# Two-layer block: FFN, attention plus recurrence, gated delta rule, gated embeddings

A Trainium2 kernel in Tile, and a series of changes to it. Each change is traced through the code, then its result is given.

The kernel runs two layers; each has a feed-forward part, a mixer, a second feed-forward part and a gated embedding step, and `resid_ln` follows a feed-forward part with a residual and layer norm. Every weight product that goes through `mm3` is three matmuls on high and low halves, accumulated in one of eight PSUM banks that `bank` and `ps` hand out and `psfree` returns. Generators enlisted by `spawn` yield operations that `tick` issues to the ScalarE, VectorE, GpSimd and TensorE between matmuls, by a model of engine time; the real ordering comes from tracked accesses to tiles and slots. In layer 1 `gdn` handles one head over four chunks of 128 tokens. It inverts a unit triangular matrix by 2-, 4-, 8-, 16- and 32-wide diagonal blocks, using the `CLEV` masks, then by 64- and 128-wide steps, and then runs the chunk recurrence.

## The inputs

The reference program's inputs, by name, type and shape:

~~~text
x: float32 [1, 512, 1024]
p: float32 [2, 1, 512, 256]
ffn1_wg: float32 [2, 1024, 2816]
ffn1_wu: float32 [2, 1024, 2816]
ffn1_wd: float32 [2, 2816, 1024]
ffn2_wg: float32 [2, 1024, 2816]
ffn2_wu: float32 [2, 1024, 2816]
ffn2_wd: float32 [2, 2816, 1024]
ln_g: float32 [2, 3, 1024]
ln_b: float32 [2, 3, 1024]
ple_wg: float32 [2, 1024, 1024]
ple_bg: float32 [2, 1024]
ple_wp: float32 [2, 256, 1024]
ab_w_in: float32 [1, 1024, 1792]
a_sinks: float32 [1, 8]
b_conv_w: float32 [1, 4, 512]
b_conv_b: float32 [1, 512]
b_wa: float32 [1, 8, 64, 64]
b_ba: float32 [1, 512]
b_wx: float32 [1, 8, 64, 64]
b_bx: float32 [1, 512]
b_lam: float32 [1, 512]
ab_w_out: float32 [1, 1024, 1024]
c_w_in: float32 [1, 1024, 4112]
c_conv_w: float32 [1, 4, 3072]
c_a_log: float32 [1, 8]
c_dt_bias: float32 [1, 8]
c_norm_g: float32 [1, 128]
c_w_out: float32 [1, 1024, 1024]
~~~

## The kernel

This version passes the check below. Parts that the changes do not touch are left out, as marked.

~~~python
import numpy as np
import concourse.bass as bass
import concourse.bacc as bacc
import concourse.tile as tile
from concourse import mybir
from concourse.bass_utils import run_bass_kernel_spmd
F32 = mybir.dt.float32
F32R = mybir.dt.float32r
AF = mybir.ActivationFunctionType
ALU = mybir.AluOpType
AX = mybir.AxisListType
P = 128
T = 512
D = 1024
DFF = 2816
KD = D // P
MF = DFF // P
NB = T // P
FULL = slice(0, T)
HALVES = (slice(0, T // 2), slice(T // 2, T))
NSLOT = 8
HSLOT = 4
NRAW = 3
NTILES = 4 * 3 * KD * MF + 2 * (KD + 2) * KD + (14 + 8) * KD + 8 + (32 + 8) * KD
NUNITS = -(-NTILES // NSLOT)
ALPHA = float((2.0 * 2) ** 0.25)
LN_EPS = 1e-5
NORM_EPS = 1e-6
VCOLS = {}
def _vec_layout():
    n = 0
    for name, w in (("ln_g", 48), ("ln_b", 48), ("ple_bg", 16), ("b_conv_w", 16), ("b_conv_b", 4),
                    ("b_ba", 4), ("b_bx", 4), ("b_lam", 4), ("c_conv_w", 96), ("c_norm_g", 1),
                    ("a_sinks", 8), ("c_a_log", 8), ("c_dt_bias", 8)):
        VCOLS[name] = (n, w)
        n += w
    return n
NV = _vec_layout()
CID, CONE, CTRI, CMASK, CIC, CLEV = 0, 128, 256, 384, 512, 544
LEVELS = (1, 2, 4, 8, 16)
NCONST = CLEV + 32 * len(LEVELS)
NEG = -1e30
class Op:
    __slots__ = ("eng", "name", "a", "kw", "out", "ins")
    def __init__(self, eng, name, a, kw):
        self.eng, self.name, self.a, self.kw = eng, name, a, kw
        aps = [x for x in a if isinstance(x, bass.AP)]
        self.out = aps[0]
        self.ins = aps[1:] + [x for n, x in kw.items() if n != "accum_out" and isinstance(x, bass.AP)]
def cells(ap):
    name = ap.tensor.name
    dims = list(ap.ap)
    c0 = ap.offset % dims[0][0]
    c1 = c0 + sum((n - 1) * st for st, n in dims[1:])
    return [(name, c) for c in range(c0 // P, c1 // P + 1)]
class Eng:
    SETS = {AF.Silu: 1, AF.Exp: 2, AF.Gelu_apprx_tanh: 4, AF.Abs_reciprocal_sqrt: 8, AF.Sqrt: 16, AF.Tanh: 7, AF.Abs: 2}
    LAT = 0.13
    def __init__(self, e, kind, k):
        self.e, self.kind, self.k, self.t, self.set = e, kind, k, 0.0, 0
        self.l = Later(self)
    def __getattr__(self, name):
        return lambda *a, **kw: self.issue(Op(self, name, a, kw))
# ... lines 64 to 76 left out
    def at(self, op):
        ready = self.k.ready
        return max([ready.get(c, 0.0) for x in op.ins for c in cells(x)] + [0.0])
# ... lines 80 to 113 left out
    def __init__(self, eng):
        self.eng = eng
    def __getattr__(self, name):
        return lambda *a, **kw: Op(self.eng, name, a, kw)
class Kern:
    def __init__(self, tc, a, order):
# ... lines 120 to 126 left out
        self.ndma = self.nsplit = 0
        self.ahead = 6
        self.gens = []
        self.ticking = False
        self.banks = [0.0] * 8
    def name(self, s):
        self.cnt += 1
        return f"{s}{self.cnt}"
    def tl(self):
        return self.big.tile([P, T], F32, tag="T", name=self.name("t"))
    def quarters(self):
        t = self.tl()
        return [t[:, c * P:(c + 1) * P] for c in range(4)]
    def tiny(self, n=8):
        if n <= 8:
            return self.tpool.tile([P, 8], F32, tag="y", name=self.name("y"))[:, 0:n]
        return self.t32pool.tile([P, 32], F32, tag="y32", name=self.name("y"))[:, 0:n]
    def st32(self):
        return self.spool.tile([P, 32], F32, name=self.name("s"))
    def ps(self):
        self.until(lambda: self.banks)
        return self.take_bank()
    def take_bank(self):
        t = self.banks.pop(0)
        p_ = self.psp.tile([P, T], F32, tag="ps", name=self.name("ps"))
        self.avail[p_.tensor.name] = t
        return p_
    def bank(self, keep=2):
        while len(self.banks) <= keep:
            yield None
        return self.take_bank()
    def psfree(self, eng):
        self.banks.append(eng.t + 0.1)
    def col(self, name, i, n=1):
        c = VCOLS[name][0] + i
        return self.vec[:, c:c + n]
    def due_at(self, op, lag=0.4):
        ops = op if isinstance(op, list) else [op]
        eng = ops[0].eng
        t = max(eng.at(o) for o in ops)
        if eng is self.PE:
            return t + PELAG
        if t <= eng.t + 0.2:
            t = 0.0
        return max(t - 0.1, eng.t - lag)
    def tick(self):
        if self.ticking:
            return False
        self.ticking = True
        moved = False
        for g in list(self.gens):
            n = 0
            while n < 12:
                n += 1
                op = g[1]
                if op is not None:
                    if self.due_at(op) > self.PE.t:
                        break
                    for o in op if isinstance(op, list) else [op]:
                        o.eng.issue(o)
                    moved = True
# ... lines 188 to 196 left out
        return moved
    def spawn(self, gen, prio=3):
        return self.enlist([gen, None, prio])
    def enlist(self, g):
        n = sum(1 for o in self.gens if o[2] <= g[2])
        self.gens.insert(n, g)
        return g
    def until(self, cond):
        n, t0 = 0, self.PE.t
        while not cond():
            if not self.tick():
                at = [self.due_at(g[1]) for g in self.gens if g[1] is not None]
                self.PE.t = max(self.PE.t + 0.02, min(at) if at else 0.0)
            n += 1
            assert n < 100000
        if DEBUG and self.PE.t > t0 + 0.5:
            import sys
            fr = sys._getframe(2)
            print(f"held at {t0:.1f} for {self.PE.t - t0:.1f} by {fr.f_code.co_name}:{fr.f_lineno}")
    def settle(self, *aps):
        at = max([self.ready.get(c, 0.0) for x in aps for c in cells(x)] + [0.0])
        while at > self.PE.t + 0.05:
            if not self.tick():
                nxt = [self.due_at(g[1]) for g in self.gens if g[1] is not None]
                self.PE.t = max(self.PE.t + 0.02, min([at] + nxt))
    def dma_unit(self, v):
        t = self.wraw.tile([P, NSLOT * P], F32, tag="wraw", name=self.name("wr"))
        self.nc.sync.dma_start(t, self.a["w"][v])
        self.raw[v] = t
        self.landing(t, 3.5)
# ... lines 227 to 257 left out
    def mm3(self, out, w, xh, xl, start, stop):
        wh, wl = w
        xh, xl = xh.bitcast(F32R), xl.bitcast(F32R)
        self.settle(wh, wl, xh)
        self.PE.matmul(out, wl, xh, start=start, stop=False)
        self.tick()
        self.PE.matmul(out, wh, xh, start=False, stop=False)
        self.tick()
        self.PE.matmul(out, wh, xl, start=False, stop=stop)
        self.tick()
    def landing(self, t, after=3.0):
        at = self.PE.t + after
        for c in cells(t):
            self.ready[c] = at
    def split(self, src):
        xh, xl = self.tl(), self.tl()
        yield self.S.l.copy(xh.bitcast(F32R), src)
        yield self.V.l.tensor_tensor(xl.bitcast(F32R), src, xh, ALU.subtract)
        return xh, xl
    def transposes(self, out, src, n=NB):
        return [self.PE.l.transpose(out[:, c * P:(c + 1) * P], src[:, c * P:(c + 1) * P], self.ident) for c in range(n)]
    def group(self, descs, x, nk=KD, halves=False):
        ps = [self.ps() for _ in descs]
        ws = {}
        for cs in (HALVES if halves else (FULL,)):
            for k in range(nk):
                xh, xl = x(k, cs)
                for m, (p_, d) in enumerate(zip(ps, descs)):
                    if (k, m) not in ws:
                        ws[k, m] = self.w(d(k))
                    self.mm3(p_[:, cs], ws[k, m], xh[:, cs], xl[:, cs], k == 0, k == nk - 1)
                    if not halves:
                        del ws[k, m]
        return ps
    def mtile(self, desc, x, nk=KD):
        p_ = self.ps()
        for k in range(nk):
            xh, xl = x(k, FULL)
            self.mm3(p_, self.w(desc(k)), xh, xl, k == 0, k == nk - 1)
        return p_
    def x(self, k, cs):
        half = 0 if cs.stop == T // 2 else 1
        self.until(lambda: self.napply[half] > k)
        return self.xh[k], self.xl[k]
    def h(self, k, cs):
        self.until(lambda: self.hs[k] is not None)
        return self.hs[k]
    def y(self, k, cs):
        self.until(lambda: self.ys[k] is not None)
        return self.ys[k]
    def ffn(self, i, n, l):
        wg, wu, wd = f"ffn{n}_wg", f"ffn{n}_wu", f"ffn{n}_wd"
        self.hs = [None] * MF
        self.ahead = 4
        def evac(j, pg, pu):
            t = self.tl()
            yield self.S.l.activation(t, pg, AF.Silu)
            self.psfree(self.S)
            yield self.V.l.tensor_tensor(t, t, pu, ALU.mult)
            self.psfree(self.V)
            self.hs[j] = yield from self.split(t)
        for g in range(MF // 2):
            descs = []
            for j in (2 * g, 2 * g + 1):
                descs.append(lambda k, j=j: (wg, i, k, j))
                descs.append(lambda k, j=j: (wu, i, k, j))
            ps = self.group(descs, self.x, halves=g == 0 and n == 2)
            for j in range(2):
                self.spawn(evac(2 * g + j, ps[2 * j], ps[2 * j + 1]), 1)
        self.resid_ln(i, l, 0.5, lambda m: (lambda k: (wd, i, k, m)), self.h, MF, 0, 1)
    def resid_ln(self, i, l, fac, desc, y, nk, ngroup, nhalf):
        S, V, G, PE = self.S, self.V, self.G, self.PE
        self.__dict__.pop("x", None)
        xf = self.xf
        st = {"taken": [0, 0], "c": False}
        V.tensor_scalar(xf[0], xf[0], ALPHA, None, ALU.mult)
        def first(p_):
            yield V.l.scalar_tensor_tensor(xf[0], p_, fac, xf[0], ALU.mult, ALU.add)
            self.psfree(V)
            hi, lo = yield from self.split(xf[0])
            pc = yield from self.bank(0)
            yield [PE.l.matmul(pc, self.ones128, hi.bitcast(F32R), start=True, stop=False),
                   PE.l.matmul(pc, self.ones128, lo.bitcast(F32R), start=False, stop=True)]
            yield V.l.tensor_tensor(xf[0], xf[0], pc, ALU.subtract)
            st["q"], st["s"] = self.tl(), self.tl()
            for m in range(1, KD):
                yield V.l.scalar_tensor_tensor(xf[m], xf[m], ALPHA, pc, ALU.mult, ALU.subtract)
            self.psfree(V)
            yield S.l.activation(st["q"], xf[0], AF.Square)
            st["c"] = True
        def take(m, p_, cs, free, add):
            while not st["c"]:
                yield None
            yield V.l.scalar_tensor_tensor(xf[m][:, cs], p_[:, cs], fac, xf[m][:, cs], ALU.mult, ALU.add)
            if free:
                self.psfree(V)
            sq = self.tl()
            yield S.l.activation(sq[:, cs], xf[m][:, cs], AF.Square)
            a, s, q = xf[m][:, cs], st["s"][:, cs], st["q"][:, cs]
            yield add.l.tensor_tensor(s, xf[0][:, cs] if m == 1 else s, a, ALU.add)
            yield add.l.tensor_tensor(q, q, sq[:, cs], ALU.add)
            for half in range(2):
                if cs == FULL or cs == HALVES[half]:
                    st["taken"][half] += 1
        if ngroup:
            ps = self.group([desc(m) for m in range(ngroup)], y, nk)
        else:
            ps = [self.mtile(desc(0), y, nk)]
        for m, p_ in enumerate(ps):
            self.spawn(first(p_) if m == 0 else take(m, p_, FULL, True, G), 1)
        for m in range(max(ngroup, 1), KD - nhalf):
            if m == KD - nhalf - 2 or nk == KD:
                self.ahead = 12 if nk == MF else 14
            self.spawn(take(m, self.mtile(desc(m), y, nk), FULL, True, G), 1)
        S.activation(self.tiny(1), self.epsln, AF.Abs_reciprocal_sqrt)
        ms = range(KD - nhalf, KD)
        ps = {m: self.ps() for m in ms}
        ws = {}
        self.xh, self.xl = [None] * KD, [None] * KD
        self.napply = [0, 0]
        st["p"] = [self.ps() for _ in range(2)]
        for half, cs in enumerate(HALVES):
            for m in ms:
                for k in range(nk):
                    if half == 0:
                        ws[m, k] = self.w(desc(m)(k))
                    yh, yl = y(k, cs)
                    self.mm3(ps[m][:, cs], ws[m, k], yh[:, cs], yl[:, cs], k == 0, k == nk - 1)
                self.spawn(take(m, ps[m], cs, half == 1, V), 1)
            self.spawn(self.tail(i, l, half, cs, st), 1)
        self.ahead = 6
    def tail(self, i, l, half, cs, st):
        S, V, PE = self.S.l, self.V.l, self.PE.l
# ... lines 391 to 394 left out
        for p_, a in ((p1, st["s"][:, cs]), (p2, st["q"][:, cs])):
            t = self.tl()
            hi, lo = t[:, 0:n].bitcast(F32R), t[:, n:T].bitcast(F32R)
            yield S.copy(hi, a)
            yield V.tensor_tensor(lo, a, t[:, 0:n], ALU.subtract)
            yield [PE.matmul(p_, self.ones1024, hi, start=True, stop=False),
                   PE.matmul(p_, self.ones1024, lo, start=False, stop=True)]
        c, d = self.tl(), self.tl()
        msq, w = c[:, 0:n], c[:, n:T]
        A, mA = d[:, 0:n], d[:, n:T]
        yield S.activation(msq, p1, AF.Square)
        yield V.tensor_tensor(w, p2, msq, ALU.subtract)
        yield S.activation(A, w, AF.Abs_reciprocal_sqrt, bias=self.epsln)
        yield S.activation(msq, A, AF.Square)
        yield V.scalar_tensor_tensor(msq, w, LN_EPS, msq, ALU.add, ALU.mult)
        yield V.scalar_tensor_tensor(A, msq, 3.0, A, ALU.subtract, ALU.mult)
        yield V.tensor_tensor(mA, p1, A, ALU.mult)
        if half:
            self.psfree(self.V)
            self.psfree(self.V)
        self.spawn(self.apply(i, l, half, cs, A, mA), 2)
    def apply(self, i, l, half, cs, A, mA):
        S, V = self.S.l, self.V.l
# ... lines 418 to 421 left out
        for r in range(KD + 2):
            if r < KD:
                cc = (i * 3 + l) * KD + r
                us[r] = self.tl()
                yield S.activation(us[r][:, n:T], mA, AF.Identity, bias=self.col("ln_b", cc), scale=self.lgp[:, cc:cc + 1])
                yield V.scalar_tensor_tensor(us[r][:, 0:n], self.xf[r][:, cs], self.lgm[:, cc:cc + 1], A, ALU.mult, ALU.mult)
            if 0 <= r - 1 < KD:
                k = r - 1
                u = us.pop(k)
                yield V.tensor_tensor(self.xf[k][:, cs], u[:, 0:n], u[:, n:T], ALU.add)
                if half == 0:
                    self.xh[k], self.xl[k] = self.tl(), self.tl()
                yield S.copy(self.xh[k][:, cs].bitcast(F32R), self.xf[k][:, cs])
            if r >= 2:
                k = r - 2
                yield V.tensor_tensor(self.xl[k][:, cs].bitcast(F32R), self.xf[k][:, cs], self.xh[k][:, cs], ALU.subtract)
                self.napply[half] = k + 1
    def load_p(self, i):
        self.p = [None, None]
        raw = []
        for k in range(2):
            t = self.tl()
            self.nc.sync.dma_start(t, self.a["p"][i, k])
            self.landing(t, 6.0)
            raw.append(t)
        for k in range(2):
            self.p[k] = yield from self.split(raw[k])
    def ple(self, i):
        S, V = self.S.l, self.V.l
        last = i == 1
        new = [None] * KD
        def px(k, cs):
            self.until(lambda: self.p[k] is not None)
            return self.p[k]
        def evac(m, p_, pp):
            t = self.tl()
            yield S.activation(t, p_, AF.Tanh, bias=self.hbg[:, i * KD + m:i * KD + m + 1], scale=0.5)
            self.psfree(self.S)
            yield V.scalar_tensor_tensor(t, t, 1.0, pp, ALU.add, ALU.mult)
            self.psfree(self.V)
            yield V.scalar_tensor_tensor(self.xf[m], t, 0.5, self.xf[m], ALU.mult, ALU.add)
            if last:
                self.nc.sync.dma_start(self.a["out"][m], self.xf[m])
            else:
                new[m] = yield from self.split(self.xf[m])
        self.spawn(self.load_p(i), 2)
        first = self.group([lambda k, m=m: ("ple_wg", i, k, m) for m in range(4)], self.x, halves=True)
        for m in range(KD):
            p_ = first[m] if m < 4 else self.mtile(lambda k: ("ple_wg", i, k, m), self.x)
            pp = self.mtile(lambda k: ("ple_wp", i, k, m), px, 2)
            self.spawn(evac(m, p_, pp), 1)
        if last:
            self.until(lambda: not self.gens)
            return
        def x(k, cs):
            self.until(lambda: new[k] is not None)
            return new[k]
        self.x = x
    def softplus(self, x, n):
        S, V = self.S.l, self.V.l
        e, s, s2, p_, o = (self.tiny(n) for _ in range(5))
        yield S.activation(e, x, AF.Abs)
        yield S.activation(e, e, AF.Exp, scale=-1.0)
        yield V.tensor_scalar(s2, e, 2.0, None, ALU.add)
        yield V.reciprocal(s2, s2)
        yield V.tensor_tensor(s, e, s2, ALU.mult)
        yield V.tensor_tensor(s2, s, s, ALU.mult)
        yield V.tensor_scalar(p_, s2, 1.0 / 17, None, ALU.mult)
        for k in range(7, 0, -1):
            yield V.scalar_tensor_tensor(p_, p_, 1.0 / (2 * k + 1), s2, ALU.add, ALU.mult)
        yield V.scalar_tensor_tensor(p_, p_, 1.0, s, ALU.add, ALU.mult)
        yield V.tensor_scalar(o, x, 0.0, None, ALU.max)
        yield V.scalar_tensor_tensor(o, p_, 2.0, o, ALU.mult, ALU.add)
        return o
    def mixer_ab(self):
        S, V = self.S.l, self.V.l
# ... lines 498 to 509 left out
        def evac(m, p_):
            kind, j = m
            t = self.tl()
            yield S.copy(t, p_)
            self.psfree(self.S)
            if kind == "k":
                self.kt = t
            elif kind == "v":
                pv = yield from self.bank()
                yield self.transposes(pv, t)
                o = self.tl()
                yield S.copy(o, pv)
                self.psfree(self.S)
                self.vtok = o
            elif kind == "q":
                self.on[j] = self.tl()
                self.done[j] = 0
                for hh in range(2):
                    self.spawn(self.attn(j, hh, t))
                while self.done[j] < 2:
                    yield None
                p_ = yield from self.bank()
                yield self.transposes(p_, self.on[j])
                self.ys[j] = yield from self.split(p_)
                self.psfree(self.V)
            else:
                self.bg[j] = t
        def go(m, p_):
            self.spawn(self.bx_evac(m[1], p_) if m[0] == "bx" else evac(m, p_), 3 if m[0] == "q" else 1)
# ... lines 539 to 548 left out
    def attn(self, j, hh, q):
        S, V, PE = self.S.l, self.V.l, self.PE.l
# ... lines 551 to 607 left out
    def conv(self, p_, cols, bias=None):
        S, V = self.S.l, self.V.l
        o = self.tl()
        if bias is None:
            yield S.activation(o, p_, AF.Identity, scale=cols[3])
        else:
            yield S.activation(o, p_, AF.Identity, bias=bias, scale=cols[3])
        for d in (1, 2, 3):
            yield V.scalar_tensor_tensor(o[:, d:T], p_[:, 0:T - d], cols[3 - d], o[:, d:T], ALU.mult, ALU.add)
        self.psfree(self.V)
        return o
    def bx_evac(self, t, p_):
        o = yield from self.conv(p_, [self.col("b_conv_w", j * 4 + t) for j in range(4)], self.col("b_conv_b", t))
        hi, lo = yield from self.split(o)
        self.rg[t] = [o, hi, lo]
    def gates(self, t):
        self.until(lambda: self.rg[t] is not None)
        x, xh, xl = self.rg[t]
        one = lambda k, cs: (xh, xl)
        pa = self.mtile(lambda k: ("b_wa", 0, 0, t), one, 1)
        px = self.mtile(lambda k: ("b_wx", 0, 0, t), one, 1)
        self.spawn(self.rg_lru(t, x, pa, px))
    def rg_lru(self, t, x, pa, px):
        S, V = self.S.l, self.V.l
# ... lines 632 to 656 left out
    def rg_sqrt(self):
        S = self.S.l
        while self.sqrt < 4:
            yield None
        yield [S.activation(self.rg[t], self.rg[t], AF.Sqrt) for t in range(4)]
        self.sqrt = 5
        while any(b is None for b in self.bg):
            yield None
        yield [S.activation(b, b, AF.Gelu_apprx_tanh) for b in self.bg]
        self.sqrt = 6
    def mixer_c(self):
        S, V = self.S.l, self.V.l
# ... lines 669 to 675 left out
        def evac(m, p_):
            kind, h = m
            if kind == "z":
                t = self.tl()
                yield S.activation(t, p_, AF.Silu)
                self.psfree(self.S)
                self.zs[h] = t
                return
            ti = {"q": 0, "k": 8, "v": 16}[kind] + h
            o = yield from self.conv(p_, [self.col("c_conv_w", j * 24 + ti) for j in range(4)])
            yield S.activation(o, o, AF.Silu)
            self.kqv[m] = o
# ... lines 688 to 696 left out
    def ba_proj(self):
        S, V, G, PE = self.S.l, self.V.l, self.G.l, self.PE.l
        while self.napply[1] < KD:
            yield None
        pb = yield from self.bank()
        for c in range(NB):
            yield [PE.matmul(pb[:, c * 16:(c + 1) * 16], self.xf[k][:, c * P:(c + 1) * P], self.w16[:, k * 16:(k + 1) * 16],
# ... lines 704 to 707 left out
        yield S.activation(v3(beta), y3[:, :, 0:8], AF.Tanh, scale=0.5)
        yield V.tensor_scalar(beta, beta, 0.5, 0.5, ALU.mult, ALU.add)
        yield V.tensor_tensor(v3(y), y3[:, :, 8:16], self.col("c_dt_bias", 0, 8)[:, None, :].to_broadcast([P, NB, 8]), ALU.add)
        self.psfree(self.V)
        sp = yield from self.softplus(y, 32)
        yield S.activation(ea, self.col("c_a_log", 0, 8), AF.Exp)
        yield V.scalar_tensor_tensor(v3(g), v3(sp), -1.0, ea[:, None, :].to_broadcast([P, NB, 8]), ALU.mult, ALU.mult)
        pc = yield from self.bank()
        yield [PE.matmul(pc[:, 0:32], self.tri, g, start=True, stop=True),
               PE.matmul(pc[:, 32:64], self.ones, g, start=True, stop=True)]
        gc, ngc, negegc, egl, kdf = (self.st32() for _ in range(5))
        yield V.tensor_copy(gc, pc[:, 0:32])
        yield V.tensor_scalar(ngc, gc, -1.0, None, ALU.mult)
        yield V.tensor_tensor(kdf, pc[:, 32:64], gc, ALU.subtract)
        yield S.activation(egl, pc[:, 32:64], AF.Exp)
        self.psfree(self.S)
        yield S.activation(negegc, gc, AF.Exp)
        yield S.activation(kdf, kdf, AF.Exp)
        yield V.tensor_scalar(negegc, negegc, -1.0, None, ALU.mult)
        pt = yield from self.bank()
        yield PE.transpose(pt[0:32, 0:P], gc, self.ident)
        gt = self.tl()
        yield V.tensor_copy(gt[0:32, 0:P], pt[0:32, 0:P])
        self.psfree(self.V)
        gd = self.dpool.tile([32, P], F32, name="gcd")
# ... lines 733 to 737 left out
    def gdn(self, h):
        S, V, G, PE = self.S.l, self.V.l, self.G.l, self.PE.l
        blk = lambda t, c: t[:, c * P:(c + 1) * P]
        b3 = lambda t: t.rearrange("p (c j) -> p c j", c=NB)
        hc = lambda t, c: t[:, c * 8 + h:c * 8 + h + 1]
        bc = lambda t: t.rearrange("p (c h) -> p c h", c=NB)[:, :, h:h + 1].to_broadcast([P, NB, P])
        while not self.ba_ready or self.active >= NACT or any((x, h) not in self.kqv for x in "kqv"):
            yield None
        self.active += 1
        t0 = self.PE.t
        k, q, v = (self.kqv.pop((x, h)) for x in "kqv")
        dt, egb = self.tl(), self.tl()
        self.nc.gpsimd.dma_start(b3(egb), self.gcd.rearrange("(c h) t -> h c t", c=NB)[h:h + 1].to_broadcast([P, NB, P]))
        self.landing(egb)
        junk, ss, rr = self.junk, self.tiny(8), self.tiny(8)
        pk = yield from self.bank()
        yield self.transposes(pk, k)
        k2, q2 = self.tl(), self.tl()
        yield S.activation(k2, k, AF.Square)
        yield S.activation(q2, q, AF.Square)
        pw = yield from self.bank()
        yield [PE.matmul(pw[:, n:n + 1], blk((k2, q2)[n // NB], n % NB), self.ones[:, 0:1], start=True, stop=True)
               for n in range(2 * NB)]
        yield V.tensor_scalar(ss, pw[:, 0:2 * NB], NORM_EPS, None, ALU.add)
        self.psfree(self.V)
        yield G.tensor_tensor(rr, ss, self.mhalf, ALU.pow)
        pv = yield from self.bank()
        yield self.transposes(pv, v)
        vtok = self.tl()
        yield S.copy(vtok, pv)
        self.psfree(self.S)
        yield V.tensor_tensor(b3(dt), b3(egb), self.mask[:, None, :].to_broadcast([P, NB, P]), ALU.add)
        yield [S.activation(blk(dt, c), blk(dt, c), AF.Exp, bias=hc(self.ngc, c)) for c in range(NB)] + [
            S.activation(egb, egb, AF.Exp)]
        ktok = self.tl()
        yield V.tensor_tensor(b3(ktok), b3(pk), rr[:, 0:4, None].to_broadcast([P, NB, P]), ALU.mult)
        self.psfree(self.V)
        pn = yield from self.bank()
        yield self.transposes(pn, ktok)
        kn = self.tl()
        yield S.copy(kn, pn)
        self.psfree(self.S)
        kdec = self.tl()
        yield G.tensor_tensor(b3(kdec), b3(ktok), bc(self.kdf), ALU.mult)
        pN = yield from self.bank()
        yield [PE.matmul(blk(pN, c), blk(kn, c), blk(kn, c), start=True, stop=True) for c in range(NB)]
        N = self.tl()
        for c in range(NB):
            yield V.scalar_tensor_tensor(blk(N, c), blk(pN, c), hc(self.beta, c), blk(dt, c), ALU.mult, ALU.mult)
        self.psfree(self.V)
        U, Tt, Y, Y2 = self.quarters()
        lev = lambda s: self.lev[:, s * 32:(s + 1) * 32]
        c3 = lambda t: t.rearrange("p (c j) -> p c j", c=NB)
        N3 = b3(N)
        nt = self.tl()
        Nd, Nh = nt[:, 0:P], nt[:, P:P + 64 * 4]
        yield [S.copy(c3(Nd)[32 * b:32 * b + 32], N3[32 * b:32 * b + 32, :, 32 * b:32 * b + 32]) for b in range(4)]
        yield V.tensor_tensor(c3(U), c3(Nd), lev(0)[:, None, :].to_broadcast([P, NB, 32]), ALU.mult)
        yield V.tensor_tensor(c3(U), c3(U), self.icomp[:, None, :].to_broadcast([P, NB, 32]), ALU.add)
        yield V.transpose(Tt, U)
        Uf, at = self.tl(), self.tl()
        yield G.memset(Uf, 0.0)
        pA = yield from self.bank()
        yield [PE.matmul(blk(pA, c), blk(kn, c), blk(q, c), start=True, stop=True) for c in range(NB)]
        pw = yield from self.bank()
        def lohi(t, s):
            v = t.rearrange("p (b g two s) -> p b g two s", two=2, s=s, g=16 // s)
            return v[:, :, :, 0, :], v[:, :, :, 1, :]
        minis = [(slice(32 * b, 32 * b + 32), slice(2 * pr, 2 * pr + 2), slice(32 * pr, 32 * pr + 32))
                 for pr in range(NB // 2) for b in range(4)]
        Uh, Y = U[:, 0:64], Y[:, 0:64]
        gs = lambda t, s: t.rearrange("p (c g s) -> p c g s", c=NB, s=s)
        yield [S.copy(gs(Nh[:, 64 * n:64 * n + 64], s), lohi(Nd, s)[1]) for n, s in enumerate(LEVELS[1:])]
        for n in range(1, len(LEVELS)):
            tlo, thi = lohi(Tt, LEVELS[n])
            nh = Nh[:, 64 * n - 64:64 * n]
            yield V.transpose(gs(Uh, LEVELS[n]), thi)
            yield [PE.matmul(pw[r, cc], nh[r, cc], tlo[r, c2], start=True, stop=True) for r, c2, cc in minis]
            yield V.tensor_tensor(Y.rearrange("p (c j) -> p c j", c=2), pw[:, 0:64].rearrange("p (c j) -> p c j", c=2),
                                  lev(n)[:, None, :].to_broadcast([P, 2, 32]), ALU.mult)
            yield [PE.matmul(pw[r, 64 + cc.start:64 + cc.stop], Uh[r, cc], Y[r, cc], start=True, stop=True)
                   for r, c2, cc in minis]
            if n == 1:
                yield V.tensor_tensor(at, pA, dt, ALU.mult)
                self.psfree(self.V)
            yield V.tensor_tensor(tlo, tlo, gs(pw[:, 64:128], LEVELS[n]), ALU.subtract)
        yield V.transpose(U, Tt)
        self.psfree(self.V)
        qg = egb
        Uf3 = b3(Uf)
        pairs = [(c, slice(o, o + 32), slice(o + 32, o + 64), slice(32 * c, 32 * c + 32)) for c in range(NB) for o in (0, 64)]
        pw = yield from self.bank()
        yield [PE.matmul(pw[g, cc], N3[f, c, g], Tt[f, cc], start=True, stop=True) for c, f, g, cc in pairs]
        Y = Y2
        yield [V.tensor_copy(Y[o + 32:o + 64, :], pw[o + 32:o + 64, 0:P]) for o in (0, 64)]
        yield [S.copy(Uf3[32 * b:32 * b + 32, :, 32 * b:32 * b + 32], c3(U)[32 * b:32 * b + 32]) for b in range(4)]
        yield [PE.matmul(pw[f, cc], Y[g, cc], U[g, cc], start=True, stop=True) for c, f, g, cc in pairs]
        yield [V.tensor_scalar(Uf3[o:o + 32, :, o + 32:o + 64], c3(pw[o:o + 32, 0:P]), -1.0, None, ALU.mult) for o in (0, 64)]
        self.psfree(self.V)
        lo, hi = slice(0, 64), slice(64, 128)
        pw = yield from self.bank()
        yield [PE.transpose(pw[lo, 64 * c:64 * c + 64], Uf3[lo, c, lo], self.ident[lo, lo]) for c in range(NB)]
        TA = self.tl()
        yield V.tensor_copy(TA[lo, 0:256], pw[lo, 0:256])
        self.psfree(self.V)
        pw = yield from self.bank()
        yield [PE.matmul(pw[hi, 64 * c:64 * c + 64], N3[lo, c, hi], TA[lo, 64 * c:64 * c + 64], start=True, stop=True)
               for c in range(NB)]
        yield V.tensor_copy(TA[hi, 0:256], pw[hi, 0:256])
        self.psfree(self.V)
        yield V.tensor_tensor(qg, q, egb, ALU.mult)
        pw = yield from self.bank()
        yield [PE.matmul(pw[lo, 64 * c:64 * c + 64], TA[hi, 64 * c:64 * c + 64], Uf3[hi, c, hi], start=True, stop=True)
               for c in range(NB)]
        yield V.tensor_scalar(Uf3[lo, :, hi], pw[lo, 0:256].rearrange("p (c j) -> p c j", c=NB), -1.0, None, ALU.mult)
        self.psfree(self.V)
        po = yield from self.bank()
        pw = yield from self.bank()
        st = None
        r_, vn, sa, sb = self.quarters()
        sso, rq = self.tiny(4), self.tiny(4)
        for c in range(NB):
            if c:
                yield PE.matmul(pw[:, 0:P], blk(kn, c), st, start=True, stop=True)
                r = r_
                yield V.scalar_tensor_tensor(r, pw[:, 0:P], hc(self.negegc, c), blk(vtok, c), ALU.mult, ALU.add)
            else:
                r = blk(vtok, 0)
            yield PE.matmul(pw[:, P:2 * P], blk(Uf, c), r, start=True, stop=True)
            yield V.tensor_scalar(vn, pw[:, P:2 * P], hc(self.beta, c), None, ALU.mult)
            if c:
                yield PE.matmul(blk(po, c), blk(qg, c), st, start=True, stop=False)
            if c < NB - 1:
                yield PE.matmul(pw[:, 2 * P:3 * P], blk(kdec, c), vn, start=True, stop=True)
                s2 = (sa, sb)[c % 2]
                if c:
                    yield V.scalar_tensor_tensor(s2, st, hc(self.egl, c), pw[:, 2 * P:3 * P], ALU.mult, ALU.add)
                else:
                    yield V.tensor_copy(s2, pw[:, 2 * P:3 * P])
                st = s2
            yield PE.matmul(blk(po, c), blk(at, c), vn, start=c == 0, stop=True)
# ... lines 879 to 902 left out
    def run(self):
        tc, nc, a = self.tc, self.nc, self.a
        V = self.V
        from contextlib import ExitStack
        with ExitStack() as es:
            pool = lambda **kw: es.enter_context(tc.tile_pool(**kw))
# ... lines 909 to 919 left out
            r0 = self.wraw.tile([P, NSLOT * P], F32, tag="wraw", name="wr0")
# ... lines 921 to 935 left out
            self.vec = self.const.tile([P, NV], F32, name="vec")
            cst = self.const.tile([P, NCONST], F32, name="cst")
            self.w16 = self.const.tile([P, KD * 16], F32, name="w16")
            nc.gpsimd.dma_start(self.vec, a["vec"])
            nc.gpsimd.dma_start(cst, a["cst"])
            nc.gpsimd.dma_start(self.w16, a["w16"])
            self.ident, self.ones = cst[:, CID:CID + P], cst[:, CONE:CONE + P]
            self.tri, self.mask = cst[:, CTRI:CTRI + P], cst[:, CMASK:CMASK + P]
            self.icomp, self.lev = cst[:, CIC:CIC + 32], cst[:, CLEV:NCONST]
            o2 = self.const.tile([P, 2 * P], F32R, name="o2")
            self.ones128, self.ones1024 = o2[:, 0:P], o2[:, P:2 * P]
            sm = self.const.tile([P, 16], F32, name="sm")
            self.epsln, self.one, self.mhalf = sm[:, 0:1], sm[:, 1:2], sm[:, 8:16]
            der = self.const.tile([P, 128], F32, name="der")
            self.lgp = der[:, 72:120]
            self.lgm, self.hbg, self.hba, self.hbx = der[:, 0:48], der[:, 48:64], der[:, 64:68], der[:, 68:72]
            G = self.G
# ... lines 953 to 956 left out
            self.xh, self.xl = [None] * KD, [None] * KD
            self.split_gen = self.spawn(self.splitter(), 4)
            def split_x():
                for k in range(KD):
                    self.xh[k], self.xl[k] = yield from self.split(self.xf[k])
                    self.napply = [k + 1, k + 1]
            self.spawn(split_x())
            for _ in range(4):
                self.tick()
            V.tensor_scalar(self.ones128, self.ones, 1.0 / P, None, ALU.mult)
            V.tensor_scalar(self.ones1024, self.ones, 1.0 / D, None, ALU.mult)
            V.tensor_scalar(self.lgp, self.col("ln_g", 0, 48), 0.5, None, ALU.mult)
            V.tensor_scalar(self.lgm, self.col("ln_g", 0, 48), -0.5, None, ALU.mult)
# ... lines 970 to 975 left out
            def lam():
                sp = yield from self.softplus(nlam, 4)
                yield V.l.tensor_scalar(self.sp2, sp, 2.0, None, ALU.mult)
                yield V.l.tensor_scalar(self.sp4, sp, -4.0, None, ALU.mult)
            self.spawn(lam())
            for i in range(2):
                self.ffn(i, 1, 0)
                if i == 0:
                    self.mixer_ab()
                else:
                    self.mixer_c()
                self.ffn(i, 2, 2)
                self.ple(i)
            assert self.nslot == NTILES, (self.nslot, NTILES)
DEBUG = False
NACT = 3
PELAG = 0.0
NBIG = 93
AB_ORDER = (("bx", 1), ("q", 1), ("g", 0), ("bx", 2), ("q", 2), ("g", 1), ("bx", 3), ("q", 3), ("g", 2),
            ("bg", 0), ("g", 3), ("bg", 1), ("bg", 2), ("bg", 3))
ZLAG = 4
C_ORDER = []
for _h in range(8 + ZLAG):
    C_ORDER += [(x, _h) for x in "kqv" if _h < 8]
    C_ORDER += [("z", _h - ZLAG)] if _h >= ZLAG else []
def consts():
    c = np.zeros((P, NCONST), np.float32)
    i = np.arange(P)
    c[:, CID:CID + P] = np.eye(P)
    c[:, CONE:CONE + P] = 1.0
    c[:, CTRI:CTRI + P] = i[:, None] <= i[None, :]
    c[:, CMASK:CMASK + P] = np.where(i[:, None] <= i[None, :], 0.0, NEG)
    r, q = (i % 32)[:, None], np.arange(32)[None, :]
    c[:, CIC:CIC + 32] = r == q
    for n, s in enumerate(LEVELS):
        same = (r // (2 * s)) == (q // (2 * s))
        if s == 1:
            m = -1.0 * (same & (r % 2 == 0) & (q % 2 == 1))
        else:
            m = r // s == q // s
        c[:, CLEV + 32 * n:CLEV + 32 * (n + 1)] = m
    return c
def alibi():
    slopes = (2.0 ** (-np.arange(1, 9, dtype=np.float32))).astype(np.float32)
    q = np.arange(P)[:, None]
    own, prev = np.arange(P)[None, :], np.arange(P)[None, :] - P
    key = np.concatenate([own, prev, own], 1)
    cq, ck = q // 64, key // 64
    ok = (ck <= cq) & (ck >= cq - 2)
    dist = np.abs(q - key).astype(np.float32)
    return np.where(ok[None], -slopes[:, None, None] * dist[None], np.float32(NEG)).astype(np.float32)
def pack_tile(w, d):
    name, i, k, m = d
    rows = slice(k * P, (k + 1) * P)
    if name == "ab_in":
        kind, j = m
# ... lines 1032 to 1053 left out
def build():
    nc = bacc.Bacc("TRN2", target_bir_lowering=False, num_devices=1)
    shapes = {"w": (NUNITS, P, NSLOT * P), "x": (KD, P, T), "p": (2, 2, P, T), "vec": (P, NV), "cst": (P, NCONST),
              "w16": (P, KD * 16), "bias": (8, P, 384)}
    a = {n: nc.dram_tensor(n, s, F32, kind="ExternalInput").ap() for n, s in shapes.items()}
    a["out"] = nc.dram_tensor("out", (KD, P, T), F32, kind="ExternalOutput").ap()
    order = []
    with tile.TileContext(nc) as tc:
        with tc.manual_schedule():
            Kern(tc, a, order).run()
    return nc, order
# ... lines 1065 to 1071 left out
    def put(name, cols):
        c, n = VCOLS[name]
        assert cols.shape == (P, n), (name, cols.shape)
        vec[:, c:c + n] = cols
# ... lines 1076 to 1094 left out
~~~

## The check

Each version is built for the chip and then run in the instruction-level simulator with its race detector on. The run must end, and the outputs must be finite and agree with the reference within bounds. A version can fail by a data race (a PSUM bank conflict among them), a semaphore race, a deadlock, NaN or inf, wrong values, a read of memory that it has not written, or a refusal by the build. The simulator fills memory that was never written with NaN and refuses most reads of bytes that still belong to an earlier tile. Tile gives a tile its slot at its first write; tiles of one tag take their slots in the order in which the code first writes them, while other ready work may be reordered; a deadlock over slots is found when the kernel is built.

## Change 1, to the kernel above

~~~diff
--- before.py
+++ after.py
@@ -752,14 +752,14 @@
         junk, ss, rr = self.junk, self.tiny(8), self.tiny(8)
         pk = yield from self.bank()
         yield self.transposes(pk, k)
-        k2, q2 = self.tl(), self.tl()
-        yield S.activation(k2, k, AF.Square)
-        yield S.activation(q2, q, AF.Square)
-        pw = yield from self.bank()
-        yield [PE.matmul(pw[:, n:n + 1], blk((k2, q2)[n // NB], n % NB), self.ones[:, 0:1], start=True, stop=True)
-               for n in range(2 * NB)]
-        yield V.tensor_scalar(ss, pw[:, 0:2 * NB], NORM_EPS, None, ALU.add)
-        self.psfree(self.V)
+        for c in range(NB):
+            yield S.activation(blk(junk, c), blk(pk, c), AF.Square, accum_out=ss[:, c:c + 1])
+        pq = yield from self.bank()
+        yield self.transposes(pq, q)
+        for c in range(NB):
+            yield S.activation(blk(junk, c), blk(pq, c), AF.Square, accum_out=ss[:, 4 + c:5 + c])
+        self.psfree(self.S)
+        yield V.tensor_scalar(ss, ss, NORM_EPS, None, ALU.add)
         yield G.tensor_tensor(rr, ss, self.mhalf, ALU.pow)
         pv = yield from self.bank()
         yield self.transposes(pv, v)
@@ -989,15 +989,11 @@
             assert self.nslot == NTILES, (self.nslot, NTILES)
 DEBUG = False
 NACT = 3
-PELAG = 0.0
+PELAG = -0.05
 NBIG = 93
 AB_ORDER = (("bx", 1), ("q", 1), ("g", 0), ("bx", 2), ("q", 2), ("g", 1), ("bx", 3), ("q", 3), ("g", 2),
             ("bg", 0), ("g", 3), ("bg", 1), ("bg", 2), ("bg", 3))
-ZLAG = 4
-C_ORDER = []
-for _h in range(8 + ZLAG):
-    C_ORDER += [(x, _h) for x in "kqv" if _h < 8]
-    C_ORDER += [("z", _h - ZLAG)] if _h >= ZLAG else []
+C_ORDER = [(x, h) for h in range(8) for x in "kqvz"]
 def consts():
     c = np.zeros((P, NCONST), np.float32)
     i = np.arange(P)
@@ -1012,7 +1008,7 @@
         if s == 1:
             m = -1.0 * (same & (r % 2 == 0) & (q % 2 == 1))
         else:
-            m = r // s == q // s
+            m = 1.0 * (same & (r % (2 * s) >= s) & (q % (2 * s) < s))
         c[:, CLEV + 32 * n:CLEV + 32 * (n + 1)] = m
     return c
 def alibi():
~~~

The change takes the squared norms of `k` and `q` in `gdn` from transposed PSUM tiles through `accum_out`, redefines the `CLEV` masks for levels above one, and alters `PELAG` and `C_ORDER`. Two things are to be checked: whether the new masks select the entries that the packed product in `pw[:, 0:64]` needs, and whether all eight columns of `ss` are written before `tensor_scalar` reads them and the `pq` bank is freed once.

`lohi(Tt, LEVELS[n])` takes 16 low and 16 high columns from each 32-wide block, and each pair of chunks in `minis` fills 32 packed columns. For s = 2, packed rows 2g and 2g+1 of `pw[:, 0:64]` are group g's high columns, and packed columns 2g and 2g+1 its low ones. The level needs row and column of one group, r // 2 == q // 2. The new mask keeps r % 4 >= 2 with q % 4 < 2: rows 2 and 3 against columns 0 and 1, which is group 1 against group 0, and every wanted entry becomes zero. At s = 16 it joins two different chunks.

Four Squares of `pk` write columns 0 to 3 of `ss` and four of `pq` write 4 to 7, all ahead of the `tensor_scalar` that reads them. `pq` is taken once and returned by one `self.psfree(self.S)` after its last Square, so the norms hold.

`Y` therefore carries foreign products into `tlo`. `Tt`, `U` and `Uf` inherit them, and the output values are wrong.

Verdict: it gives wrong values.

Result: the version gave wrong values.

~~~text
output 0 (1, 512, 1024): relative error 1.869e-01 (under 2e-2 is asked for); farthest at (0, 477, 633): -0.8074571490287781 for -2.3819100856781006
~~~

## Change 2, to the kernel above

~~~diff
--- before.py
+++ after.py
@@ -800,28 +800,17 @@
         pA = yield from self.bank()
         yield [PE.matmul(blk(pA, c), blk(kn, c), blk(q, c), start=True, stop=True) for c in range(NB)]
         pw = yield from self.bank()
-        def lohi(t, s):
-            v = t.rearrange("p (b g two s) -> p b g two s", two=2, s=s, g=16 // s)
-            return v[:, :, :, 0, :], v[:, :, :, 1, :]
-        minis = [(slice(32 * b, 32 * b + 32), slice(2 * pr, 2 * pr + 2), slice(32 * pr, 32 * pr + 32))
-                 for pr in range(NB // 2) for b in range(4)]
-        Uh, Y = U[:, 0:64], Y[:, 0:64]
-        gs = lambda t, s: t.rearrange("p (c g s) -> p c g s", c=NB, s=s)
-        yield [S.copy(gs(Nh[:, 64 * n:64 * n + 64], s), lohi(Nd, s)[1]) for n, s in enumerate(LEVELS[1:])]
-        for n in range(1, len(LEVELS)):
-            tlo, thi = lohi(Tt, LEVELS[n])
-            nh = Nh[:, 64 * n - 64:64 * n]
-            yield V.transpose(gs(Uh, LEVELS[n]), thi)
-            yield [PE.matmul(pw[r, cc], nh[r, cc], tlo[r, c2], start=True, stop=True) for r, c2, cc in minis]
-            yield V.tensor_tensor(Y.rearrange("p (c j) -> p c j", c=2), pw[:, 0:64].rearrange("p (c j) -> p c j", c=2),
-                                  lev(n)[:, None, :].to_broadcast([P, 2, 32]), ALU.mult)
-            yield [PE.matmul(pw[r, 64 + cc.start:64 + cc.stop], Uh[r, cc], Y[r, cc], start=True, stop=True)
-                   for r, c2, cc in minis]
-            if n == 1:
+        minis = [(slice(32 * b, 32 * b + 32), c, 32 * c) for c in range(NB) for b in range(4)]
+        for s in range(1, len(LEVELS)):
+            yield [PE.matmul(pw[r, o:o + 32], N3[r, c, r], Tt[r, o:o + 32], start=True, stop=True) for r, c, o in minis]
+            yield V.tensor_tensor(c3(Y), c3(pw[:, 0:P]), lev(s)[:, None, :].to_broadcast([P, NB, 32]), ALU.mult)
+            yield [PE.matmul(pw[r, P + o:P + o + 32], Y[r, o:o + 32], U[r, o:o + 32], start=True, stop=True)
+                   for r, c, o in minis]
+            if s == 1:
                 yield V.tensor_tensor(at, pA, dt, ALU.mult)
                 self.psfree(self.V)
-            yield V.tensor_tensor(tlo, tlo, gs(pw[:, 64:128], LEVELS[n]), ALU.subtract)
-        yield V.transpose(U, Tt)
+            yield V.tensor_tensor(U, U, pw[:, P:2 * P], ALU.subtract)
+            yield V.transpose(Tt, U)
         self.psfree(self.V)
         qg = egb
         Uf3 = b3(Uf)
@@ -989,15 +978,11 @@
             assert self.nslot == NTILES, (self.nslot, NTILES)
 DEBUG = False
 NACT = 3
-PELAG = 0.0
+PELAG = -0.05
 NBIG = 93
 AB_ORDER = (("bx", 1), ("q", 1), ("g", 0), ("bx", 2), ("q", 2), ("g", 1), ("bx", 3), ("q", 3), ("g", 2),
             ("bg", 0), ("g", 3), ("bg", 1), ("bg", 2), ("bg", 3))
-ZLAG = 4
-C_ORDER = []
-for _h in range(8 + ZLAG):
-    C_ORDER += [(x, _h) for x in "kqv" if _h < 8]
-    C_ORDER += [("z", _h - ZLAG)] if _h >= ZLAG else []
+C_ORDER = [(x, h) for h in range(8) for x in "kqvz"]
 def consts():
     c = np.zeros((P, NCONST), np.float32)
     i = np.arange(P)
~~~

The change replaces the packed level loop in `gdn` with full 32-column products that update `U` and transpose it into `Tt`, and alters `PELAG` and `C_ORDER`. Two things are to be checked: whether the `CLEV` masks built by `consts` keep exactly the off-diagonal entries of `Y` that each full-width level needs, and whether the tag `T` slots suffice when `C_ORDER` issues each `z` beside its own head.

`consts` builds `lev(1)` to `lev(4)` with s = 2, 4, 8, 16 as `m = r // s == q // s`, the s-by-s diagonal blocks. The TensorE page of the Trainium skill gives a matmul as `lhsT.T @ rhs`, so `pw[:, 0:P]` is the transposed block of `N3` times `Tt`, now 32 columns wide and unpacked. A level must keep high rows against low columns; for s = 2 that includes row 2, column 0. There r // 2 is 1 and q // 2 is 0, so the entry is dropped, while row 0, column 0 stays.

`lev(0)` and `icomp` start `U` inside 2-wide blocks, and no mask reaches outside a 16-wide block. Hence every `Y` and `U` is block-diagonal, and rows 0 to 15, columns 16 to 31 of each `U` block stay zero.

Each of the 32 `C_ORDER` entries leaves one tag `T` tile, `conv`'s `o` or z's `t`, so n entries leave n tiles in either order, and the new loop calls no `tl()`. The reorder alters no operand. The inverse, and so the output, is wrong.

Verdict: it gives wrong values.

Result: the version gave wrong values.

~~~text
output 0 (1, 512, 1024): relative error 3.709e-01 (under 2e-2 is asked for); farthest at (0, 357, 148): -0.29629647731781006 for 2.6065926551818848
~~~

## Change 3, to the kernel above

~~~diff
--- before.py
+++ after.py
@@ -752,14 +752,14 @@
         junk, ss, rr = self.junk, self.tiny(8), self.tiny(8)
         pk = yield from self.bank()
         yield self.transposes(pk, k)
-        k2, q2 = self.tl(), self.tl()
-        yield S.activation(k2, k, AF.Square)
-        yield S.activation(q2, q, AF.Square)
-        pw = yield from self.bank()
-        yield [PE.matmul(pw[:, n:n + 1], blk((k2, q2)[n // NB], n % NB), self.ones[:, 0:1], start=True, stop=True)
-               for n in range(2 * NB)]
-        yield V.tensor_scalar(ss, pw[:, 0:2 * NB], NORM_EPS, None, ALU.add)
-        self.psfree(self.V)
+        for c in range(NB):
+            yield S.activation(blk(junk, c), blk(pk, c), AF.Square, accum_out=ss[:, c:c + 1])
+        pq = yield from self.bank()
+        yield self.transposes(pq, q)
+        for c in range(NB):
+            yield S.activation(blk(junk, c), blk(pq, c), AF.Square, accum_out=ss[:, 4 + c:5 + c])
+        self.psfree(self.S)
+        yield V.tensor_scalar(ss, ss, NORM_EPS, None, ALU.add)
         yield G.tensor_tensor(rr, ss, self.mhalf, ALU.pow)
         pv = yield from self.bank()
         yield self.transposes(pv, v)
@@ -789,10 +789,9 @@
         lev = lambda s: self.lev[:, s * 32:(s + 1) * 32]
         c3 = lambda t: t.rearrange("p (c j) -> p c j", c=NB)
         N3 = b3(N)
-        nt = self.tl()
-        Nd, Nh = nt[:, 0:P], nt[:, P:P + 64 * 4]
-        yield [S.copy(c3(Nd)[32 * b:32 * b + 32], N3[32 * b:32 * b + 32, :, 32 * b:32 * b + 32]) for b in range(4)]
-        yield V.tensor_tensor(c3(U), c3(Nd), lev(0)[:, None, :].to_broadcast([P, NB, 32]), ALU.mult)
+        for b in range(4):
+            r = slice(32 * b, 32 * b + 32)
+            yield V.tensor_tensor(c3(U)[r], N3[r, :, r], lev(0)[r, None, :].to_broadcast([32, NB, 32]), ALU.mult)
         yield V.tensor_tensor(c3(U), c3(U), self.icomp[:, None, :].to_broadcast([P, NB, 32]), ALU.add)
         yield V.transpose(Tt, U)
         Uf, at = self.tl(), self.tl()
@@ -800,28 +799,17 @@
         pA = yield from self.bank()
         yield [PE.matmul(blk(pA, c), blk(kn, c), blk(q, c), start=True, stop=True) for c in range(NB)]
         pw = yield from self.bank()
-        def lohi(t, s):
-            v = t.rearrange("p (b g two s) -> p b g two s", two=2, s=s, g=16 // s)
-            return v[:, :, :, 0, :], v[:, :, :, 1, :]
-        minis = [(slice(32 * b, 32 * b + 32), slice(2 * pr, 2 * pr + 2), slice(32 * pr, 32 * pr + 32))
-                 for pr in range(NB // 2) for b in range(4)]
-        Uh, Y = U[:, 0:64], Y[:, 0:64]
-        gs = lambda t, s: t.rearrange("p (c g s) -> p c g s", c=NB, s=s)
-        yield [S.copy(gs(Nh[:, 64 * n:64 * n + 64], s), lohi(Nd, s)[1]) for n, s in enumerate(LEVELS[1:])]
-        for n in range(1, len(LEVELS)):
-            tlo, thi = lohi(Tt, LEVELS[n])
-            nh = Nh[:, 64 * n - 64:64 * n]
-            yield V.transpose(gs(Uh, LEVELS[n]), thi)
-            yield [PE.matmul(pw[r, cc], nh[r, cc], tlo[r, c2], start=True, stop=True) for r, c2, cc in minis]
-            yield V.tensor_tensor(Y.rearrange("p (c j) -> p c j", c=2), pw[:, 0:64].rearrange("p (c j) -> p c j", c=2),
-                                  lev(n)[:, None, :].to_broadcast([P, 2, 32]), ALU.mult)
-            yield [PE.matmul(pw[r, 64 + cc.start:64 + cc.stop], Uh[r, cc], Y[r, cc], start=True, stop=True)
-                   for r, c2, cc in minis]
-            if n == 1:
+        minis = [(slice(32 * b, 32 * b + 32), c, 32 * c) for c in range(NB) for b in range(4)]
+        for s in range(1, len(LEVELS)):
+            yield [PE.matmul(pw[r, o:o + 32], N3[r, c, r], Tt[r, o:o + 32], start=True, stop=True) for r, c, o in minis]
+            yield V.tensor_tensor(c3(Y), c3(pw[:, 0:P]), lev(s)[:, None, :].to_broadcast([P, NB, 32]), ALU.mult)
+            yield [PE.matmul(pw[r, P + o:P + o + 32], Y[r, o:o + 32], U[r, o:o + 32], start=True, stop=True)
+                   for r, c, o in minis]
+            if s == 1:
                 yield V.tensor_tensor(at, pA, dt, ALU.mult)
                 self.psfree(self.V)
-            yield V.tensor_tensor(tlo, tlo, gs(pw[:, 64:128], LEVELS[n]), ALU.subtract)
-        yield V.transpose(U, Tt)
+            yield V.tensor_tensor(U, U, pw[:, P:2 * P], ALU.subtract)
+            yield V.transpose(Tt, U)
         self.psfree(self.V)
         qg = egb
         Uf3 = b3(Uf)
~~~

The change takes the squared norms in `gdn` through `accum_out` on transposed tiles, fills `U` straight from `N3`, and runs the level loop on full 32-column blocks. Two things are to be checked: whether `ss` holds the row sums of both `pk` and `pq` with each bank freed once after its last read, and whether the `lev(s)` masks from `consts` keep exactly the entries of `Y` that each full-width level needs.

Each Square on `blk(pk, c)` carries `accum_out=ss[:, c:c + 1]`; the Trainium skill's page on ScalarE activation tables says this output sums the results along the free dimension. `pk` has tokens on partitions, so columns 0 to 3 are the squared norms of k, and `pq` fills columns 4 to 7 for q. All eight precede the `tensor_scalar` on `ss`. `pq` returns by one `self.psfree(self.S)` after its fourth Square, and `pk` by the `psfree` after `ktok`. This place holds.

For s above 1 `consts` still has `m = r // s == q // s`, which suited packed columns. The loop now forms whole 32-wide products, where a level needs rows r % (2s) >= s against columns q % (2s) < s of the same 2s block. For those r // s exceeds q // s by one, so all of them are zeroed.

What passes instead is each diagonal block. `CMASK` is 0 on the diagonal, so `N` has diagonal entries, and `U`'s unit diagonal is altered. At s = 16 the quarter at rows 0 to 15, columns 16 to 31 is still empty. `Uf` is no inverse, and the output values are wrong.

Verdict: it gives wrong values.

Result: the version gave wrong values.

~~~text
output 0 (1, 512, 1024): relative error 3.709e-01 (under 2e-2 is asked for); farthest at (0, 357, 148): -0.29629629850387573 for 2.6065926551818848
~~~
